# Gated three-branch transformer block with attention, convolution and final norm

A Trainium2 kernel in raw Bass, and a series of changes to it. Each change is traced through the code, then its result is given.

The weights arrive as a stream of units through a three-slot ring: Sync loads raw, the Scalar engine writes the float32r high part, the Vector engine writes the low part, and the Tensor engine multiplies high and low parts into one of three PSUM banks. Eight heads produce three branch results each, which the Scalar queue stores from y_a and y_b (y_c is the same tile) to y_dram. The first of sixteen merge blocks reloads the branch results as y_hi and y_lo; each block gates and adds them, and all merged blocks but the last go through m_dram; the output projection adds the residual and applies a final norm. The four inner scopes are opened and closed in turn, so their SBUF tiles share addresses. Order between engines comes only from semaphores such as lo_done, pe_used, evac_done and y_stored.

## The inputs

The reference program's inputs, by name, type and shape:

~~~text
x: float32 [1, 512, 2048]
norm_g: float32 [1, 2048]
w_in: float32 [1, 2048, 24576]
gate_b: float32 [1, 6144]
lambda_q1: float32 [1, 64]
lambda_k1: float32 [1, 64]
lambda_q2: float32 [1, 64]
lambda_k2: float32 [1, 64]
subln_g: float32 [1, 128]
conv_w: float32 [1, 3, 1024]
w_branch_a: float32 [1, 1024, 2048]
w_branch_b: float32 [1, 1024, 2048]
w_branch_c: float32 [1, 1024, 2048]
w_out: float32 [1, 2048, 2048]
final_g: float32 [2048]
~~~

## The kernel

This version passes the check below. Parts that the changes do not touch are left out, as marked.

~~~python
import math
from contextlib import ExitStack
import concourse.bass as bass
from concourse import mybir
P = 128
D = 2048
T = 512
KT = D // P
HEADS = 8
HU = 8 * P
RING = 3
NBLK1, NBLK2, NBLK3 = 18, 6, 16
NHU1, NHU2 = 36, 9
W1 = HEADS * NHU1
W2 = KT * NHU2
W3 = 2 * NBLK3
LAM_INIT = 0.8 - 0.6 * math.exp(-0.3 * 0)
EPS = 1e-6
FAR = 1e30
SCALE_A = 64 ** -0.5
SCALE_B = 128 ** -0.5
C_MA, C_M0, C_M12, C_ID, C_ONE, C_SL = 0, 512, 512 + 515, 1283, 1283 + 128, 1283 + 256
C_END = C_SL + 4 * HEADS
S_G, S_GB, S_SUB, S_CONV, S_FG = 0, 16, 64, 65, 89
S_END = 105
Y_ITEMS = [1, 2, 2, 2, 2, 2, 1, 0, 0]
M_ITEMS = [0, 0, 0, 0, 2, 2, 1, 2, 1]
N_Y, N_M = 12, 8
AQ, AK, AV, AZ, Q0, K0, Q1, K1, Q2, K2, V0, V1, V2, BZ, CB, CC, CX, CZ = range(NBLK1)
def first_merged_ring():
    ticks, y = [], 0
    for t in range(NHU2):
        items = [("y", y + m) for m in range(Y_ITEMS[t])]
        y += Y_ITEMS[t]
        ticks.append(items + [("w", W1 + RING + t)])
    return ticks
def last_merged_ring():
    ticks, m = [], 0
    for t in range(NHU2):
        ticks.append([("w", W1 + (KT - 1) * NHU2 + RING + t)] + [("m", m + x) for x in range(M_ITEMS[t])])
        m += M_ITEMS[t]
    return ticks
R_FIRST = W1 + RING
R_LAST = W1 + N_Y + (KT - 1) * NHU2 + RING
PLACE = {x: R_FIRST + n for n, x in enumerate(x for tick in first_merged_ring() for x in tick)}
PLACE |= {x: R_LAST + n for n, x in enumerate(x for tick in last_merged_ring() for x in tick)}
R_OUT = R_LAST + NHU2 + N_M
SPLIT = [AQ, AK, Q0, K0]
STAGED = SPLIT + [AV, V0, V1, V2]
TURN_P, TURN_V = [5, 8, 11, 14], [7, 10, 13]
TURN_SPLIT = [0, 1, 2, 3, 4, 5, 7, 8, 11, 14]
SPLIT_AT = (0, 8, 10)
FIRST_UNITS = [(0, 0), (1, 0), (0, 1), (1, 1)]
X_LOADS = [(0, 1), (1, 1)] + [(k, 2) for k in range(2, KT, 2)]
SQ_VECTOR, SQ_SCALAR = [9, 10], list(range(11, KT))
SQ_POOL = [k for k in range(KT) if k not in SQ_VECTOR + SQ_SCALAR]
X_ADDS = len(SQ_VECTOR + SQ_SCALAR)
BY_POOL = [3, 7, 11, 15]
BY_VECTOR = [k for k in range(KT) if k not in BY_POOL]
def program(nc, wst, x_t, cols_d, lam_d, const_d, out_d):
    f32, f32r = mybir.dt.float32, mybir.dt.float32r
    ALU, ACT, AX = mybir.AluOpType, mybir.ActivationFunctionType, mybir.AxisListType
    y_dram = nc.dram_tensor("y_dram", (3 * HEADS, P, T), f32, kind="Internal").ap()
    m_dram = nc.dram_tensor("m_dram", (KT, P, T), f32, kind="Internal").ap()
    with ExitStack() as ctx:
        def sb_in(c):
            return lambda name, shape, dt=f32: c.enter_context(nc.sbuf_tensor(name, shape, dt))
        def sem(name):
            return ctx.enter_context(nc.semaphore(name))
        sb = sb_in(ctx)
        act_hi, act_lo = sb("act_hi", [P, KT, T], f32r), sb("act_lo", [P, KT, T], f32r)
        raw = [sb(f"raw{i}", [P, HU]) for i in range(RING)]
        w_hi = [sb(f"w_hi{i}", [P, HU], f32r) for i in range(RING)]
        w_lo = [sb(f"w_lo{i}", [P, HU], f32r) for i in range(RING)]
        rstd = sb("rstd", [P, T])
        cols = sb("cols", [P, S_END])
        eps = sb("eps", [P, 1])
        lam_col = sb("lam_col", [P, 1])
        gsub = sb("gsub", [P, 1])
        ones = sb("ones", [P, P])
        ident = sb("ident", [P, P])
        with ExitStack() as c1:
            s1 = sb_in(c1)
            y_b, y_a = s1("y_b", [P, T]), s1("y_a", [P, T])
            y_c = y_b
            masks = s1("masks", [P, C_ID])
            slopes = s1("slopes", [P, 4 * HEADS])
            slope = s1("slope", [P, 4])
            taps = s1("taps", [P, 3])
            lam_in = s1("lam_in", [1, 4 * 64])
            lam_w = s1("lam_w", [1, 2 * 64])
            lam_s = s1("lam_s", [1, 8])
            nmax, sums, rsum = s1("nmax", [P, 2]), s1("sums", [P, 2]), s1("rsum", [P, 2])
            small_words = 2 * T + C_ID + 4 * HEADS + 7 + 6 * 64 + 8 + 6 + 64
            stage = [s1(f"stage{n}", [P, T]) for n in range(2)]
            z = s1("z", [P, T])
            cb, cc, cx = s1("cb", [P, T]), s1("cc", [P, T]), s1("cx", [P, T])
            blk = {b: stage[b % 2] for b in STAGED} | {AZ: z, BZ: z, CZ: z, CB: cb, CC: cc, CX: cx}
            for b in (Q1, K1, Q2, K2):
                blk[b] = s1(f"qk{b}", [P, T])
            qk_hi = {b: s1(f"qk_hi{b}", [P, T], f32r) for b in SPLIT}
            qk_lo = {b: s1(f"qk_lo{b}", [P, T], f32r) for b in SPLIT}
            v_hi, v_lo = s1("v_hi", [P, 4, P], f32r), s1("v_lo", [P, 4, P], f32r)
            v_g = {g: s1(f"v_g{g}", [P, 4, P]) for g in (1, 2)}
            pt_hi, pt_lo = s1("pt_hi", [P, 16 * P], f32r), s1("pt_lo", [P, 16 * P], f32r)
            pt_g = s1("pt_g", [P, 2, 4, P])
            sq_hi, sq_lo = s1("sq_hi", [P, T], f32r), s1("sq_lo", [P, T], f32r)
            ones_r = s1("ones_r", [P, P], f32r)
            th, tmp_a, o_a = s1("th", [P, T]), s1("tmp_a", [P, T]), s1("o_a", [P, T])
            sq_a, inv_a = th, tmp_a
            sc, pr = s1("sc", [P, 2 * T]), s1("pr", [P, 6 * P])
            u = s1("u", [P, T + 2])
            sc_a = sc[:, :].rearrange("p (m q) -> p m q", m=2)
            pt_a = [t[:, :].rearrange("p (n q) -> p n q", n=4) for t in (pt_hi, pt_lo)]
            pt_b = [t[:, :].rearrange("p (n c b) -> p n c b", n=4, c=4) for t in (pt_hi, pt_lo)]
        with ExitStack() as c0:
            s0 = sb_in(c0)
            s0("below", [P, small_words])
            x_raw = s0("x_raw", [P, KT, T])
            xacc, xacc_pool = s0("xacc", [P, T]), s0("xacc_pool", [P, T])
        with ExitStack() as c2:
            s2 = sb_in(c2)
            gate = [s2(f"gate{b}", [P, T]) for b in range(3)]
            merged = s2("merged", [P, T])
            y_hi, y_lo = s2("y_hi", [P, 3 * HEADS, T], f32r), s2("y_lo", [P, 3 * HEADS, T], f32r)
        with ExitStack() as c3:
            s3 = sb_in(c3)
            s3("kept", [P, 4 * T])
            res = s3("res", [P, KT, T])
            rsq = [s3(f"rsq{i}", [P, T]) for i in range(RING)]
            racc = s3("racc", [P, T])
            frstd = s3("frstd", [P, T])
            fcol = s3("fcol", [P, 4])
        pb = [ctx.enter_context(nc.psum_tensor(f"proj{i}", [P, T], f32)) for i in range(RING)]
        sc_ps = [ctx.enter_context(nc.psum_tensor(f"sc_ps{i}", [P, T], f32)) for i in range(2)]
        tr_ps = [ctx.enter_context(nc.psum_tensor(f"tr_ps{i}", [P, T], f32)) for i in range(2)]
        o_ps = ctx.enter_context(nc.psum_tensor("o_ps", [P, T], f32))
        cols_in, lam_ones_in, const_in = sem("cols_in"), sem("lam_ones_in"), sem("const_in")
        x_in = [sem(f"x_in{i}") for i in range(len(X_LOADS))]
        res_in = sem("res_in")
        raw_in = [sem(f"raw_in{i}") for i in range(RING)]
        y_stored = [sem(f"y_stored{b}") for b in range(3)]
        m_stored = sem("m_stored")
        out_stored = sem("out_stored")
        hi_done, lo_done, pe_used = sem("hi_done"), sem("lo_done"), sem("pe_used")
        evac_done = sem("evac_done")
        xh_done, xl_done = sem("xh_done"), sem("xl_done")
        xsq_done, xacc_add, ss_done, std_done = sem("xsq_done"), sem("xacc_add"), sem("ss_done"), sem("std_done")
        pool_sq, pool_add = sem("pool_sq"), sem("pool_add")
        sq_split = sem("sq_split")
        qh_done, ql_done, t_hi = sem("qh_done"), sem("ql_done"), sem("t_hi")
        m15_hi, m15_lo = sem("m15_hi"), sem("m15_lo")
        lam_sum, lam_exp, lam_set, lam_bc = sem("lam_sum"), sem("lam_exp"), sem("lam_set"), sem("lam_bc")
        s_ready, s_free = sem("s_ready"), sem("s_free")
        t_ready, t_free = sem("t_ready"), sem("t_free")
        o_ready, o_free = sem("o_ready"), sem("o_free")
        biased, exp_done, p_ready = sem("biased"), sem("exp_done"), sem("p_ready")
        th_ready, sq_ready, sd_ready, y_ready = sem("th_ready"), sem("sq_ready"), sem("sd_ready"), sem("y_ready")
        gate_done, m_ready = sem("gate_done"), sem("m_ready")
        rsq_done, racc_done, rg_done = sem("rsq_done"), sem("racc_done"), sem("rg_done")
        fcol_done, frstd_ps, frstd_done, fin_ready = sem("fcol_done"), sem("frstd_ps"), sem("frstd_done"), sem("fin_ready")
        fin_pool = sem("fin_pool")
        dve_step = sem("dve_step")
        block = ctx.enter_context(nc.Block())
        def natural(ap):
            return ap
        def by_class(ap):
            return ap.rearrange("p (b c) -> p c b", c=4)
        def as_class(ap):
            return ap.rearrange("p (c b) -> p c b", c=4)
        @block.sync
        def _(sp):
            def load_w(slot, n):
                src = wst[n, :, :] if isinstance(n, int) else wst[bass.ds(n, 1), :, :].rearrange("o p f -> p (o f)")
                sp.dma_start(raw[slot][:, :], src).then_inc(raw_in[slot], 16)
            def load_pair(slot, dram, item):
                sp.dma_start(raw[slot][:, :].rearrange("p (t q) -> p t q", t=2),
                             dram[2 * item:2 * item + 2, :, :].rearrange("t p q -> p t q")).then_inc(raw_in[slot], 16)
            sp.dma_start(cols[:, :], cols_d).then_inc(cols_in, 16)
            for g, (k, n) in enumerate(X_LOADS):
                if k in SPLIT_AT:
                    load_w(SPLIT_AT.index(k), SPLIT_AT.index(k))
                sp.dma_start(x_raw[:, k:k + n, :], x_t[k:k + n, :, :].rearrange("k p t -> p k t")).then_inc(x_in[g], 16)
            sp.dma_start(masks[:, :], const_d[:, 0:C_ID]).then_inc(const_in, 16)
            sp.dma_start(ident[:, :], const_d[:, C_ID:C_ID + P]).then_inc(const_in, 16)
            sp.dma_start(slopes[:, :], const_d[:, C_SL:C_END]).then_inc(const_in, 16)
            with sp.Fori(1, W1 // RING + 1) as i:
                for s in range(RING):
                    sp.wait_ge(lo_done, RING * i + s - RING + 1)
                    load_w(s, RING * i + s)
            for b in range(2):
                sp.wait_ge(y_stored[b], 16 * (HEADS + 1))
            r = W1 + RING
            for kind, n in [x for tick in first_merged_ring() for x in tick]:
                sp.wait_ge(lo_done, r - RING + 1)
                if kind == "y":
                    if n == N_Y - 1:
                        sp.wait_ge(y_stored[2], 16 * (HEADS + 1))
                    load_pair(r % RING, y_dram, n)
                else:
                    load_w(r % RING, n)
                r += 1
            n0 = W1 + NHU2 + RING
            with sp.Fori(0, (KT - 2) * NHU2 // RING) as i:
                for s in range(RING):
                    sp.wait_ge(lo_done, RING * i + (r + s - RING + 1))
                    load_w((r + s) % RING, RING * i + (n0 + s))
            r += (KT - 2) * NHU2
            for kind, n in [x for tick in last_merged_ring() for x in tick]:
                sp.wait_ge(lo_done, r - RING + 1)
                if kind == "m" and n < N_M - 1:
                    sp.wait_ge(m_stored, 16 * (2 * n + 3))
                    load_pair(r % RING, m_dram, n)
                elif kind == "m":
                    sp.wait_ge(m_stored, 16 * KT)
                    sp.dma_start(raw[r % RING][:, 0:T], m_dram[KT - 2, :, :]).then_inc(raw_in[r % RING], 16)
                else:
                    load_w(r % RING, n)
                r += 1
            n0 = W1 + W2 + RING
            left = W3 - RING
            with sp.Fori(0, left // RING) as i:
                for s in range(RING):
                    sp.wait_ge(lo_done, RING * i + (r + s - RING + 1))
                    load_w((r + s) % RING, RING * i + (n0 + s))
            for s in range(left - left % RING, left):
                sp.wait_ge(lo_done, r + s - RING + 1)
# ... lines 228 to 245 left out
            def add_squares(m, s):
                pool.wait_ge(rsq_done, 3 * m + (2 + s))
                pool.wait_ge(racc_done, 3 * m + (1 + s))
                nc.gpsimd.tensor_tensor(racc[:, :], racc[:, :], rsq[(1 + s) % RING][:, :], ALU.add).then_inc(racc_done, 1)
# ... lines 250 to 258 left out
        def _(pe):
            pe.sem_inc(pe_used, RING)
            def three(out, w_h, w_l, a_h, a_l, first, last):
                nc.tensor.matmul(out, w_h, a_h, start=first, stop=False)
                nc.tensor.matmul(out, w_h, a_l, start=False, stop=False)
                return nc.tensor.matmul(out, w_l, a_h, start=False, stop=last)
            def multiply(bank, slot, m_hi, m_lo, k0, first, last, fresh=False):
                for k in range(8):
                    if fresh:
                        pe.wait_ge(xl_done, k0 + k + 1)
                    ws = slice(k * P, (k + 1) * P)
                    end = three(pb[bank][:, :], w_hi[slot][:, ws], w_lo[slot][:, ws], m_hi[:, k0 + k, :],
                                m_lo[:, k0 + k, :], first and k == 0, last and k == 7)
                end.then_inc(pe_used, 1)
            def scaled(i, b):
                pe.wait_ge(evac_done, NBLK1 * i + (RING + b + 1))
            def split_ready(i, b):
                pe.wait_ge(ql_done, len(SPLIT) * i + (SPLIT.index(b) + 1))
# ... lines 277 to 286 left out
            def turn(i, idx, tiles):
                pe.wait_ge(t_free, 16 * i + (idx + 1))
                for n, tile in enumerate(tiles):
                    end = nc.tensor.transpose(tr_ps[idx % 2][:, n * P:(n + 1) * P], tile, ident[:, :])
                end.then_inc(t_ready, 1)
            def probs_a(i, q):
                pe.wait_ge(p_ready, 8 * i + (q + 1))
                turn(i, 1 + q, [pr[:, n * P:(n + 1) * P] for n in range(q + 1)])
            def values_a(i):
                pe.wait_ge(t_free, 16 * i + (2 + 5))
                pe.wait_ge(o_free, 2 * i + 1)
                for n in range(4):
                    end = three(o_ps[:, n * P:T], v_hi[:, n, :], v_lo[:, n, :], pt_a[0][:, n, n * P:T],
                                pt_a[1][:, n, n * P:T], n == 0, n == 3)
                end.then_inc(o_ready, 1)
            def squares_a(i):
                pe.wait_ge(sq_split, i + 1)
                pe.wait_ge(s_free, 9 * i + 5)
                nc.tensor.matmul(sc_ps[0][:, :], ones_r[:, :], sq_hi[:, :], start=True, stop=False)
                nc.tensor.matmul(sc_ps[0][:, :], ones_r[:, :], sq_lo[:, :], start=False, stop=True).then_inc(s_ready, 1)
# ... lines 307 to 317 left out
            def probs_b(i, c):
                pe.wait_ge(p_ready, 8 * i + (5 + c))
                turn(i, TURN_P[c], [pr[:, n * P:(n + 1) * P] for n in range(4)])
                turn(i, TURN_P[c] + 1, [pr[:, n * P:(n + 1) * P] for n in range(4, 6)])
# ... lines 322 to 333 left out
            def quarter(tile):
                return [tile[:, n * P:(n + 1) * P] for n in range(4)]
# ... lines 336 to 381 left out
            blocks(0, 2)
            with pe.Fori(1, HEADS) as i:
                blocks(i, 0)
            def merge_block(evac, ready, y_needed=(0, 0, 0)):
# ... lines 386 to 390 left out
                for b in range(3):
# ... lines 392 to 395 left out
                    multiply(b, (6 + b) % RING, y_hi, y_lo, 8 * b, True, True)
            evac0 = NBLK1 * HEADS
            merge_block(evac0, [W1 + t + 1 if t < RING else PLACE["w", W1 + t] + 1 for t in range(NHU2)],
                        [PLACE["y", 4 * b + 3] + 1 for b in range(3)])
            with pe.Fori(1, KT - 1) as j:
                merge_block(NBLK2 * j + evac0, [NHU2 * j + (W1 + N_Y + t + 1) for t in range(NHU2)])
            n_last = W1 + (KT - 1) * NHU2
            merge_block(NBLK2 * (KT - 1) + evac0,
                        [n_last + N_Y + t + 1 if t < RING else PLACE["w", n_last + t] + 1 for t in range(NHU2)])
            evac0 += NBLK2 * KT
            n0 = W1 + W2
            def out_block(bank, slot, evac, ready):
                pe.wait_ge(evac_done, evac + 1)
                for half in range(2):
                    for sem_, value in ready[half]:
                        pe.wait_ge(sem_, value)
                    multiply(bank, (slot + half) % RING, act_hi, act_lo, 8 * half, half == 0, half == 1)
            out_block(0, 0, evac0, [[(lo_done, PLACE["w", n0] + 1), (lo_done, PLACE["m", 3] + 1)],
                                    [(lo_done, PLACE["w", n0 + 1] + 1), (lo_done, PLACE["m", 7] + 1), (m15_lo, 1)]])
            def out_round(m):
                for s in range(3):
                    at = [R_OUT + 2 * s + half for half in range(2)]
                    ready = [[(lo_done, 6 * m + x)] for x in at]
                    out_block((1 + s) % RING, (2 + 2 * s) % RING, 3 * m + (evac0 + 1 + s), ready)
# ... lines 420 to 436 left out
        def _(act):
# ... lines 438 to 440 left out
            for b in range(3):
                act.sem_inc(y_stored[b], 16)
            act.sem_inc(m_stored, 16)
            def split_hi(slot_raw, slot_w, used, loads):
                act.wait_ge(raw_in[slot_raw], 16 * loads)
                act.wait_ge(pe_used, used)
                nc.scalar.activation(w_hi[slot_w][:, :], raw[slot_raw][:, :], ACT.Copy).then_inc(hi_done, 1)
            def split_hi_pair(slot_raw, dst, item, loads):
                act.wait_ge(raw_in[slot_raw], 16 * loads)
                nc.scalar.activation(dst[:, 2 * item:2 * item + 2, :].rearrange("p t q -> p (t q)"),
                                     raw[slot_raw][:, :], ACT.Copy).then_inc(hi_done, 1)
            def split_1(i, t):
                split_hi(t % RING, t % RING, NHU1 * i + (t + RING + 1), (NHU1 // RING) * i + (t // RING + 2))
            def square_x(k):
                act.wait_ge(xl_done, k + 1)
                nc.scalar.activation(x_raw[:, k, :], x_raw[:, k, :], ACT.Square).then_inc(xsq_done, 1)
# ... lines 457 to 469 left out
            def root_of_mean():
                act.wait_ge(ss_done, 1)
                nc.scalar.activation(rstd[:, :], o_ps[:, :], ACT.Sqrt, scale=1.0 / D, bias=eps[:, :]).then_inc(std_done, 1)
            def exps(i, idx, tile, spans, scale):
                act.wait_ge(biased, 8 * i + (idx + 1))
                for m, (lo, hi) in enumerate(spans):
                    end = nc.scalar.activation(tile[:, lo:hi], tile[:, lo:hi], ACT.Exp, scale=scale,
                                               bias=nmax[:, m:m + 1], accum_out=sums[:, m:m + 1])
                end.then_inc(exp_done, 1)
            def turned(i, idx, dst, n):
                assert idx in TURN_SPLIT
                act.wait_ge(t_ready, 16 * i + (idx + 1))
                nc.scalar.activation(dst, tr_ps[idx % 2][:, 0:n * P].rearrange("p (n q) -> p n q", n=n),
                                     ACT.Copy).then_inc(t_hi, 1)
            def split_block(i, w):
                act.wait_ge(evac_done, NBLK1 * i + (RING + w + 1))
                nc.scalar.activation(qk_hi[w][:, :], blk[w][:, :], ACT.Copy).then_inc(qh_done, 1)
            def tanh_half(i, w):
                act.wait_ge(evac_done, NBLK1 * i + (RING + w + 1))
                nc.scalar.activation(th[:, :], blk[w][:, :], ACT.Tanh, scale=0.5).then_inc(th_ready, 1)
            def store_y(i, b, tile):
                act.dma_start(y_dram[bass.ds(i + HEADS * b, 1), :, :].rearrange("o p q -> p (o q)"), tile[:, :]).then_inc(y_stored[b], 16)
            def head(i):
                fresh = isinstance(i, int)
                for w in range(NBLK1):
# ... lines 495 to 528 left out
                    if w == 9:
                        act.wait_ge(y_ready, 2 * i + 1)
                        store_y(i, 0, y_a)
                    if w == 15:
                        act.wait_ge(o_free, 2 * i + 3)
                        store_y(i, 1, y_b)
                    if w == CZ:
                        act.wait_ge(y_ready, 2 * i + 2)
                        store_y(i, 2, y_c)
            head(0)
            with act.Fori(1, HEADS) as i:
                head(i)
            def tanh_gate(done, b, col):
                act.wait_ge(evac_done, done)
                nc.scalar.activation(gate[b][:, :], gate[b][:, :], ACT.Tanh, scale=0.5, bias=col).then_inc(gate_done, 1)
            evac0 = NBLK1 * HEADS + RING
            r = W1 + RING
            for t, tick in enumerate(first_merged_ring()):
# ... lines 547 to 587 left out
            def split_3(m, t):
                a, b = r + 2 + t, n + 2 + t
                split_hi(a % RING, b % RING, 6 * m + (b + 1), 2 * m + (a // RING + 1))
            def square_out(evac, k, s, rounds):
# ... lines 592 to 601 left out
                nc.scalar.activation(x_k, x_k, ACT.Copy, scale=g_k).then_inc(rg_done, 1)
            evac1 = NBLK1 * HEADS + NBLK2 * KT + RING
            for t in range(2):
                a, b = r + t, n + t
                split_hi(a % RING, b % RING, b + 1, a // RING + 1)
            square_out(evac1 + 1, 0, 0, None)
            def out_round(m, splits):
                for s in range(3):
                    for half in range(2):
                        if 2 * s + half < splits:
                            split_3(m, 2 * s + half)
                    k = 3 * m + (1 + s)
                    square_out(3 * m + (evac1 + 2 + s), k, (1 + s) % RING,
                               None if isinstance(m, int) and k < RING else 3 * m + (s - 1))
# ... lines 616 to 627 left out
        def _(dve):
            steps = {"base": 0, "n": 0, "i": 0, "per": 0}
            def link(ins):
                steps["n"] += 1
                ins.then_inc(dve_step, 1)
                done = steps["base"] + steps["n"]
                dve.wait_ge(dve_step, steps["per"] * steps["i"] + done if steps["per"] else done)
            def enter(i, per):
                steps.update(i=i, per=per, base=steps["base"] + steps["n"], n=0)
            def leave(count):
                assert steps["n"] == steps["per"], steps
                steps.update(base=steps["base"] + steps["per"] * count, n=0, i=0, per=0)
# ... lines 640 to 645 left out
            def split_lo(slot_raw, slot_w, hi):
                dve.wait_ge(hi_done, hi)
                tt(w_lo[slot_w][:, :], raw[slot_raw][:, :], w_hi[slot_w][:, :].bitcast(f32), ALU.subtract).then_inc(lo_done, 1)
            def split_lo_pair(slot_raw, lo, hi_part, item, hi):
                dve.wait_ge(hi_done, hi)
                tt(lo[:, 2 * item:2 * item + 2, :].rearrange("p t q -> p (t q)"), raw[slot_raw][:, :],
                   hi_part[:, 2 * item:2 * item + 2, :].rearrange("p t q -> p (t q)").bitcast(f32), ALU.subtract).then_inc(lo_done, 1)
            def split_1(i, t):
                split_lo(t % RING, t % RING, NHU1 * i + (t + RING + 1))
            def x_low(k):
                dve.wait_ge(xh_done, k + 1)
                stt(act_lo[:, k, :], x_raw[:, k, :], cols[:, S_G + k:S_G + k + 1], act_hi[:, k, :].bitcast(f32),
                    ALU.mult, ALU.subtract).then_inc(xl_done, 1)
# ... lines 659 to 691 left out
            def reciprocal_root():
                dve.wait_ge(std_done, 1)
                nc.vector.memset(u[:, 0:2], 0.0)
                nc.vector.tensor_copy(ones_r[:, :], ones[:, :])
                link(nc.vector.reciprocal(rstd[:, :], rstd[:, :]))
                dve.wait_ge(lam_bc, 1)
                nc.vector.tensor_copy(lam_col[:, :], tr_ps[0][:, 0:1])
# ... lines 699 to 718 left out
            def norm_a(i, q):
                n = P * (q + 1)
                dve.wait_ge(exp_done, 8 * i + (q + 1))
                link(nc.vector.reciprocal(rsum[:, :], sums[:, :]))
                link(tt(rsum[:, 1:2], rsum[:, 1:2], lam_col[:, :], ALU.mult))
                link(ts(tmp_a[:, 0:n], sc_a[:, 1, 0:n], rsum[:, 1:2], None, ALU.mult))
                stt(pr[:, 0:n], sc_a[:, 0, 0:n], rsum[:, 0:1], tmp_a[:, 0:n], ALU.mult, ALU.subtract).then_inc(p_ready, 1)
# ... lines 726 to 738 left out
            def norm_b(i, c):
                dve.wait_ge(exp_done, 8 * i + (5 + c))
                link(nc.vector.reciprocal(rsum[:, 0:1], sums[:, 0:1]))
                ts(pr[:, :], sc[:, 0:6 * P], rsum[:, 0:1], None, ALU.mult).then_inc(p_ready, 1)
            def turned(i, idx, hi_part, dst, n):
                dve.wait_ge(t_hi, len(TURN_SPLIT) * i + (TURN_SPLIT.index(idx) + 1))
                tt(dst, tr_ps[idx % 2][:, 0:n * P].rearrange("p (n q) -> p n q", n=n), hi_part.bitcast(f32),
                   ALU.subtract).then_inc(t_free, 1)
            def turned_whole(i, idx, dst, n):
                dve.wait_ge(t_ready, 16 * i + (idx + 1))
                nc.vector.tensor_copy(dst, tr_ps[idx % 2][:, 0:n * P].rearrange("p (n q) -> p n q", n=n)).then_inc(t_free, 1)
            def split_block(i, w):
                dve.wait_ge(qh_done, len(SPLIT) * i + (SPLIT.index(w) + 1))
                tt(qk_lo[w][:, :], blk[w][:, :], qk_hi[w][:, :].bitcast(f32), ALU.subtract).then_inc(ql_done, 1)
            def silu(i, idx, w):
                dve.wait_ge(th_ready, 3 * i + (idx + 1))
                link(stt(blk[w][:, :], th[:, :], 1.0, blk[w][:, :], ALU.add, ALU.mult))
            def head(i):
                fresh = isinstance(i, int)
                link(nc.vector.tensor_copy(slope[:, :], slopes[:, bass.ds(4 * i, 4)]))
                link(nc.vector.tensor_copy(taps[:, :], cols[:, bass.ds(3 * i + S_CONV, 3)]))
                for w in range(NBLK1):
                    if 3 <= w < 7:
                        norm_a(i, w - 3)
                    if 11 <= w < 15:
                        norm_b(i, w - 11)
                    if not (fresh and w < 2):
                        split_1(i, 2 * w)
                    if fresh and w == 0:
                        split_1(i, 1)
                        split_1(i, 2)
                        reciprocal_root()
                    if w == 4:
                        silu(i, 0, AZ)
                    if w == 12:
                        turned(i, TURN_V[0], v_hi[:, :, :], v_lo[:, :, :], 4)
                    if w in (13, 14):
                        turned_whole(i, TURN_V[w - 12], v_g[w - 12][:, :, :], 4)
                    if w == 14:
                        silu(i, 1, BZ)
                    if w == 9:
                        dve.wait_ge(sd_ready, i + 1)
                        link(nc.vector.reciprocal(inv_a[:, :], inv_a[:, :]))
                        link(stt(o_a[:, :], o_a[:, :], gsub[:, :], inv_a[:, :], ALU.mult, ALU.mult))
                        dve.wait_ge(y_stored[0], 16 * i + 16)
                        stt(y_a[:, :], o_a[:, :], 0.5, blk[AZ][:, :], ALU.mult, ALU.mult).then_inc(y_ready, 1)
                    scale_block(i, w)
                    if not (fresh and w == 0):
                        split_1(i, 2 * w + 1)
                    if w in SPLIT:
                        split_block(i, w)
                    if 2 <= w < 6:
                        bias_a(i, w - 2)
                    if 10 <= w < 14:
                        bias_b(i, w - 10)
                    if w == 3:
                        turned(i, 0, v_hi[:, :, :], v_lo[:, :, :], 4)
                    if 3 <= w < 7:
                        q = w - 3
                        turned(i, 1 + q, *[t[:, 0:q + 1, q * P:(q + 1) * P] for t in pt_a], q + 1)
                    if 11 <= w < 15:
                        c = w - 11
                        turned(i, TURN_P[c], *[t[:, :, c, :] for t in pt_b], 4)
                        turned_whole(i, TURN_P[c] + 1, pt_g[:, :, c, :], 2)
                    if w == 7:
                        dve.wait_ge(o_ready, 2 * i + 1)
                        nc.vector.tensor_copy(o_a[:, :], o_ps[:, :]).then_inc(o_free, 1)
                        dve.wait_ge(sq_ready, i + 1)
                        tt(sq_lo[:, :], sq_a[:, :], sq_hi[:, :].bitcast(f32), ALU.subtract).then_inc(sq_split, 1)
                    if w == 8:
                        dve.wait_ge(s_ready, 9 * i + 5)
                        ts(sq_a[:, :], sc_ps[0][:, :], 1.0 / P, EPS, ALU.mult, ALU.add).then_inc(s_free, 1)
                    if w == 15:
                        dve.wait_ge(o_ready, 2 * i + 2)
                        dve.wait_ge(y_stored[1], 16 * i + 16)
                        dve.wait_ge(y_stored[2], 16 * i + 16)
                        stt(y_b[:, :].rearrange("p (b c) -> p b c", c=4), o_ps[:, :].rearrange("p (c b) -> p b c", c=4), 0.5,
                            blk[BZ][:, :].rearrange("p (b c) -> p b c", c=4), ALU.mult, ALU.mult).then_inc(o_free, 1)
                    if w == CX:
                        dve.wait_ge(evac_done, NBLK1 * i + (RING + CX + 1))
                        link(tt(u[:, 2:T + 2], blk[CC][:, :], blk[CX][:, :], ALU.mult))
                        link(ts(blk[CC][:, :], u[:, 2:T + 2], taps[:, 2:3], None, ALU.mult))
                        link(stt(blk[CC][:, :], u[:, 1:T + 1], taps[:, 1:2], blk[CC][:, :], ALU.mult, ALU.add))
                        link(stt(blk[CC][:, :], u[:, 0:T], taps[:, 0:1], blk[CC][:, :], ALU.mult, ALU.add))
                        link(tt(blk[CC][:, :], blk[CC][:, :], blk[CB][:, :], ALU.mult))
                    if w == CZ:
                        silu(i, 2, CZ)
                        dve.wait_ge(y_stored[2], 16 * i + 16)
                        dve.wait_ge(y_stored[1], 16 * i + 32)
                        stt(y_c[:, :], blk[CC][:, :], 0.5, blk[CZ][:, :], ALU.mult, ALU.mult).then_inc(y_ready, 1)
            dve.wait_ge(const_in, 16 * 3)
            before = steps["n"]
            head(0)
            links = steps["n"] - before - 1
            with dve.Fori(1, HEADS) as i:
                enter(i - 1, links)
                head(i)
                leave(HEADS - 1)
            def merge(j, t, used, gates):
                if t in (1, 3, 5):
                    b = t // 2
                    dve.wait_ge(pe_used, used)
                    tt(gate[b][:, :], pb[b][:, :], rstd[:, :], ALU.mult).then_inc(evac_done, 1)
                if t >= 6:
                    b = t - 6
                    dve.wait_ge(pe_used, used)
                    dve.wait_ge(gate_done, gates)
                    stt(gate[b][:, :], gate[b][:, :], 1.0, pb[b][:, :], ALU.add, ALU.mult).then_inc(evac_done, 1)
                    if b == 1:
                        dve.wait_ge(evac_done, NBLK2 * j + (NBLK1 * HEADS + RING + 5))
                        link(tt(gate[0][:, :], gate[0][:, :], gate[1][:, :], ALU.add))
                    if b == 2:
                        dve.wait_ge(evac_done, NBLK2 * j + (NBLK1 * HEADS + RING + 6))
                        dve.wait_ge(m_stored, 16 * j + 16)
                        tt(merged[:, :], gate[0][:, :], gate[2][:, :], ALU.add).then_inc(m_ready, 1)
            n_last = W1 + (KT - 1) * NHU2
            r = W1 + RING
            for t, tick in enumerate(first_merged_ring()):
                for kind, n in tick:
                    if kind == "y":
                        split_lo_pair(r % RING, y_lo, y_hi, n, r + 1)
                    else:
                        split_lo(r % RING, n % RING, r + 1)
                    r += 1
                if t == 1:
                    for b in range(3):
                        dve.wait_ge(y_stored[b], 16 * (HEADS + 1))
                merge(0, t, W1 + RING + t + 1, 3)
            with dve.Fori(1, KT - 1) as j:
                enter(j - 1, 1)
                for t in range(NHU2):
                    split_lo(t % RING, t % RING, NHU2 * j + (W1 + N_Y + RING + t + 1))
                    merge(j, t, NHU2 * j + (W1 + RING + t + 1), 3 * j + 3)
                leave(KT - 2)
            r = R_LAST
            for t, tick in enumerate(last_merged_ring()):
                if t >= 6:
                    merge(KT - 1, t, n_last + RING + t + 1, 3 * KT)
                for kind, n in tick:
                    if kind == "w":
                        split_lo(r % RING, n % RING, r + 1)
                    elif n < N_M - 1:
                        split_lo_pair(r % RING, act_lo, act_hi, n, r + 1)
                    else:
                        dve.wait_ge(hi_done, r + 1)
                        tt(act_lo[:, KT - 2, :], raw[r % RING][:, 0:T], act_hi[:, KT - 2, :].bitcast(f32),
                           ALU.subtract).then_inc(lo_done, 1)
                    r += 1
                if t < 6:
                    merge(KT - 1, t, n_last + RING + t + 1, 3 * KT)
            dve.wait_ge(m15_hi, 1)
            tt(act_lo[:, KT - 1, :], merged[:, :], act_hi[:, KT - 1, :].bitcast(f32), ALU.subtract).then_inc(m15_lo, 1)
            r, n = R_OUT, W1 + W2 + RING
            def add_residual(used, bank, blk_i):
                dve.wait_ge(pe_used, used)
                x_i = res[:, blk_i, :] if isinstance(blk_i, int) else res[:, bass.ds(blk_i, 1), :].rearrange("p o q -> p (o q)")
                stt(x_i, pb[bank][:, :], 0.5, x_i, ALU.mult, ALU.add).then_inc(evac_done, 1)
            for t in range(2):
                split_lo((r + t) % RING, (n + t) % RING, r + t + 1)
            dve.wait_ge(res_in, 16)
            add_residual(n + 2, 0, 0)
            def out_round(m, splits):
                for s in range(3):
                    for half in range(2):
                        t = 2 * s + half
                        if t < splits:
                            split_lo((r + 2 + t) % RING, (n + 2 + t) % RING, 6 * m + (r + 2 + t + 1))
                    add_residual(6 * m + (n + 2 + 2 * s + 2), (1 + s) % RING, 3 * m + (1 + s))
            with dve.Fori(0, 4) as m:
                out_round(m, 6)
            out_round(4, 3)
            dve.wait_ge(std_done, 2)
            nc.vector.reciprocal(fcol[:, :], fcol[:, :]).then_inc(fcol_done, 1)
            dve.wait_ge(frstd_done, 1)
            for k in BY_VECTOR:
                tt(res[:, k, :], res[:, k, :], frstd[:, :], ALU.mult).then_inc(fin_ready, 1)
def kernel(**inputs):
    import numpy as np
    import concourse.bacc as bacc
    from concourse.bass_utils import run_bass_kernel_spmd
    def get(name):
        return np.ascontiguousarray(inputs[name])
    const = np.zeros((P, C_END), np.float32)
    p = np.arange(P)[:, None]
    dist = p + (T - P) - np.arange(T)[None, :]
    const[:, C_MA:C_MA + T] = np.where(dist >= 0, dist, FAR)
    dist = 4 * p + 3 - np.arange(515)[None, :]
    const[:, C_M0:C_M0 + 515] = np.where((dist >= 0) & (dist <= 128), dist, FAR)
    dist = 4 * (p - np.arange(P)[None, :])
    const[:, C_M12:C_M12 + P] = np.where(dist >= 0, dist, FAR)
    const[:, C_M12 + P:C_M12 + 2 * P] = np.where((dist >= 0) & (dist % 16 == 0), dist, FAR)
    const[:, C_ID:C_ID + P] = np.eye(P)
    const[:, C_ONE:C_ONE + P] = 1.0
    slopes = 2.0 ** (-8.0 * np.arange(1, 4 * HEADS + 1) / (4 * HEADS))
    for h in range(HEADS):
        const[:, C_SL + 4 * h] = -slopes[h] / SCALE_A
        for g in range(3):
            const[:, C_SL + 4 * h + 1 + g] = -slopes[HEADS + g * HEADS + h] / SCALE_B
    def units(w, half):
        return w[half * 8 * P:(half + 1) * 8 * P].reshape(8, P, -1, P).transpose(2, 1, 0, 3).reshape(-1, P, HU)
    w_in = get("w_in")[0]
    wi = [units(w_in, half) for half in range(2)]
    wb = [units(get(f"w_branch_{x}")[0], 0) for x in "abc"]
    wo = [units(get("w_out")[0], half) for half in range(2)]
    nb = HEADS
    order = [0, nb, 2 * nb, 3 * nb]
    b0 = 4 * nb
    order += [b0, b0 + nb, b0 + 3 * nb, b0 + 4 * nb, b0 + 6 * nb, b0 + 7 * nb]
    order += [b0 + 2 * nb, b0 + 5 * nb, b0 + 8 * nb, b0 + 9 * nb]
    c0 = b0 + 10 * nb
    order += [c0, c0 + nb, c0 + 2 * nb, c0 + 3 * nb]
    g0 = c0 + 4 * nb
    wst = np.empty((W1 + W2 + W3, P, HU), np.float32)
    n = 0
    for h in range(HEADS):
        for b in order:
            for half in range(2):
                wst[n] = wi[half][b + h]
                n += 1
    for n_first, (w, half) in enumerate(FIRST_UNITS):
        wst[n_first] = wi[half][order[w]]
    for j in range(KT):
        for b in range(3):
            for half in range(2):
                wst[n] = wi[half][g0 + b * KT + j]
                n += 1
        for b in range(3):
            wst[n] = wb[b][j]
            n += 1
    for j in range(NBLK3):
        for half in range(2):
            wst[n] = wo[half][j]
            n += 1
    x_t = np.ascontiguousarray(get("x")[0].T).reshape(KT, P, T)
    cols = np.concatenate([
        get("norm_g")[0].reshape(KT, P).T,
        get("gate_b")[0].reshape(3, KT, P).transpose(2, 1, 0).reshape(P, 48),
        get("subln_g")[0].reshape(P, 1),
        get("conv_w")[0].reshape(3, HEADS, P).transpose(2, 1, 0).reshape(P, 24),
        get("final_g").reshape(KT, P).T], axis=1)
    lam = np.stack([get(f"lambda_{x}")[0] for x in ("q1", "k1", "q2", "k2")]).reshape(1, 256)
    arrays = {"wst": wst, "x_t": x_t, "cols_d": np.ascontiguousarray(cols), "lam_d": lam, "const_d": const}
    nc = bacc.Bacc("TRN2", target_bir_lowering=False, num_devices=1)
    args = [nc.dram_tensor(k, a.shape, mybir.dt.from_np(a.dtype), kind="ExternalInput").ap() for k, a in arrays.items()]
    args.append(nc.dram_tensor("out_0", (KT, P, T), mybir.dt.float32, kind="ExternalOutput").ap())
    program(nc, *args)
    r = run_bass_kernel_spmd(nc, [arrays], core_ids=[0])
    return r.results[0]["out_0"].reshape(D, T).T.reshape(1, T, D)
~~~

## The check

Each version is built for the chip and then run in the instruction-level simulator with its race detector on. The run must end, and the outputs must be finite and agree with the reference within bounds. A version can fail by a data race (a PSUM bank conflict among them), a semaphore race, a deadlock, NaN or inf, wrong values, a read of memory that it has not written, or a refusal by the build. The simulator fills memory that was never written with NaN and refuses most reads of bytes that still belong to an earlier tile.

## Change 1, to the kernel above

~~~diff
--- before.py
+++ after.py
@@ -91,7 +91,7 @@
             lam_w = s1("lam_w", [1, 2 * 64])
             lam_s = s1("lam_s", [1, 8])
             nmax, sums, rsum = s1("nmax", [P, 2]), s1("sums", [P, 2]), s1("rsum", [P, 2])
-            small_words = 2 * T + C_ID + 4 * HEADS + 7 + 6 * 64 + 8 + 6 + 64
+            small_words = C_ID + 4 * HEADS + 7 + 6 * 64 + 8 + 6 + 64
             stage = [s1(f"stage{n}", [P, T]) for n in range(2)]
             z = s1("z", [P, T])
             cb, cc, cx = s1("cb", [P, T]), s1("cc", [P, T]), s1("cx", [P, T])
~~~

The change drops 2 * T from small_words, so that x_raw, xacc and xacc_pool start 1024 words lower while the first scope keeps its layout. Two things are to be checked: whether xacc and xacc_pool are finished with before the tiles now sharing their bytes are written, and whether x_raw stays clear of masks, slopes and the other small tiles for as long as it is in use.

With `small_words` at 1784, `x_raw` covers words 1784 to 9975, `xacc` 9976 to 10487 and `xacc_pool` 10488 to 10999. The latter two share bytes with `qk_lo`, which starts near word 9912. The Vector engine writes `qk_lo` in `split_block`, first at w = 0, after `reciprocal_root()` has waited for std_done; `root_of_mean` raises that only after ss_done, when the sum is in `o_ps`. That place is ordered.

The small tiles did not move: `y_b` and `y_a` fill words 0 to 1023, `masks` 1024 to 2306, and `lam_in` about 2346 to 2601. `x_raw[:, 1, :]` is words 2296 to 2807, so on partition 0 it lies over `lam_in`. Sync issues its x loads with no `wait_ge` anywhere before them, so the second x load is ordered against no load of the lambda inputs. The Trainium skill's page "DMA: Bandwidth & Descriptors" says that only a waited completion semaphore orders two DMAs.

The `masks` load also hits `x_raw` without a wait, but Sync issues it after all the x loads. The unordered write over `lam_in` is met first.

Verdict: it fails with a data race.

Result: the version failed with a data race.

~~~text
RaceCondition: Single-core race (core 0)
WRITE(x_raw) without proper synchronization with prior op WRITE(lam_in) that updates lam_ones_in to 16, but this WRITE only waited on lam_ones_in >= 0. Both are SDMA packets (numbered per (queue, engine) ring, over the whole run, in the order their producers registered them): prior is packets on HWDGE queue of Activation (qActDynamicHW) engines 0 (#0 on engine 0); current is packets on HWDGE queue of SP (qSPDynamicHW) engines 0,1,2,3,4,5,6,7,8,9,10,11,12,13,14,15 (#3 on engine 0): different DMA queues, and nothing but a waited semaphore orders packets across queues. Remedy: wait the earlier DM [cut]
[cut]
~~~

## Change 2, to the kernel above

~~~diff
--- before.py
+++ after.py
@@ -860,9 +860,6 @@
                     else:
                         split_lo(r % RING, n % RING, r + 1)
                     r += 1
-                if t == 1:
-                    for b in range(3):
-                        dve.wait_ge(y_stored[b], 16 * (HEADS + 1))
                 merge(0, t, W1 + RING + t + 1, 3)
             with dve.Fori(1, KT - 1) as j:
                 enter(j - 1, 1)
~~~

The change removes the Vector engine's wait on the three y_stored semaphores after the splits of tick 1 in the first merged block. Two things are to be checked: whether the last head's store of y_c has finished reading y_b before merge writes gate[0], and whether completion of the last store from y_a reaches the Vector engine by another chain before merge writes gate[1].

`y_b` is the first tile of its scope and `gate[0]` the first of scope `c2`, so both hold words 0 to 511. y_stored[2] starts at 16 and gains 16 per head; the last `store_y(i, 2, y_c)`, with i = 7, takes it from 128 to 144. The Vector engine's own wait in that head, `dve.wait_ge(y_stored[2], 16 * i + 16)`, asks for 128, which head 6's store supplies. `merge` at t = 1 then waits for pe_used >= 293, a count of multiplies, and writes `gate[0]`. The splits of ticks 0 and 1 handle y0 to y2, loaded after y_stored[0] and y_stored[1] only; Sync waits for y_stored[2] at item 11, in tick 6. The Scalar engine issued the store earlier, but issue is not completion.

`y_a` and `gate[1]` share words 512 to 1023. Sync waits for y_stored[0] >= 144 before the first y load; that load raises raw_in, `split_hi_pair` raises hi_done, and the Vector engine waits on it in tick 0. `gate[1]` is written at t = 3, so this place is ordered.

At tick 1, `gate[0]` can overwrite `y_b` while the store is still reading it.

Verdict: it fails with a data race.

Result: the version failed with a data race.

~~~text
RaceCondition: Single-core race (core 0)
WRITE(gate0) without proper synchronization with prior op READ(y_b) that updates y_stored2 to 144, but this WRITE only waited on y_stored2 >= 128. The prior op is SDMA packets on HWDGE queue of Activation (qActDynamicHW) engines 0,1,2,3,4,5,6,7,8,9,10,11,12,13,14,15 (#25 on engine 0).
Prior Instruction I-4398 : ACT DMACopy out=[dt.float32@y_dram_set:R[Activation_tmp_4396][[512, 128], [1, 512]], R64[Activation_bcreg1_lo:Activation_bcreg1_hi]] in=[dt.float32@y_b_set:[[512, 128], [1, 512]], R64[Activation_bcreg1_lo:Activation_bcreg1_hi]] queue=qActDynamicHW mode=Copy oob_is_err=True cce_op=AluOpType.bypass single_packet=False ant_dge_precooked=True  update:S[y_stored2]+=16
[cut]
~~~

## Change 3, to the kernel above

~~~diff
--- before.py
+++ after.py
@@ -23,8 +23,8 @@
 C_END = C_SL + 4 * HEADS
 S_G, S_GB, S_SUB, S_CONV, S_FG = 0, 16, 64, 65, 89
 S_END = 105
-Y_ITEMS = [1, 2, 2, 2, 2, 2, 1, 0, 0]
-M_ITEMS = [0, 0, 0, 0, 2, 2, 1, 2, 1]
+Y_ITEMS = [2, 2, 2, 1, 2, 1, 1, 1, 0]
+M_ITEMS = [0, 0, 0, 0, 2, 2, 2, 2, 0]
 N_Y, N_M = 12, 8
 AQ, AK, AV, AZ, Q0, K0, Q1, K1, Q2, K2, V0, V1, V2, BZ, CB, CC, CX, CZ = range(NBLK1)
 def first_merged_ring():
@@ -81,8 +81,6 @@
         ident = sb("ident", [P, P])
         with ExitStack() as c1:
             s1 = sb_in(c1)
-            y_b, y_a = s1("y_b", [P, T]), s1("y_a", [P, T])
-            y_c = y_b
             masks = s1("masks", [P, C_ID])
             slopes = s1("slopes", [P, 4 * HEADS])
             slope = s1("slope", [P, 4])
@@ -91,7 +89,7 @@
             lam_w = s1("lam_w", [1, 2 * 64])
             lam_s = s1("lam_s", [1, 8])
             nmax, sums, rsum = s1("nmax", [P, 2]), s1("sums", [P, 2]), s1("rsum", [P, 2])
-            small_words = 2 * T + C_ID + 4 * HEADS + 7 + 6 * 64 + 8 + 6 + 64
+            small_words = C_ID + 4 * HEADS + 7 + 6 * 64 + 8 + 6 + 64
             stage = [s1(f"stage{n}", [P, T]) for n in range(2)]
             z = s1("z", [P, T])
             cb, cc, cx = s1("cb", [P, T]), s1("cc", [P, T]), s1("cx", [P, T])
@@ -109,6 +107,8 @@
             th, tmp_a, o_a = s1("th", [P, T]), s1("tmp_a", [P, T]), s1("o_a", [P, T])
             sq_a, inv_a = th, tmp_a
             sc, pr = s1("sc", [P, 2 * T]), s1("pr", [P, 6 * P])
+            y_a, y_b = s1("y_a", [P, T]), s1("y_b", [P, T])
+            y_c = y_b
             u = s1("u", [P, T + 2])
             sc_a = sc[:, :].rearrange("p (m q) -> p m q", m=2)
             pt_a = [t[:, :].rearrange("p (n q) -> p n q", n=4) for t in (pt_hi, pt_lo)]
@@ -860,9 +860,6 @@
                     else:
                         split_lo(r % RING, n % RING, r + 1)
                     r += 1
-                if t == 1:
-                    for b in range(3):
-                        dve.wait_ge(y_stored[b], 16 * (HEADS + 1))
                 merge(0, t, W1 + RING + t + 1, 3)
             with dve.Fori(1, KT - 1) as j:
                 enter(j - 1, 1)
@@ -872,8 +869,6 @@
                 leave(KT - 2)
             r = R_LAST
             for t, tick in enumerate(last_merged_ring()):
-                if t >= 6:
-                    merge(KT - 1, t, n_last + RING + t + 1, 3 * KT)
                 for kind, n in tick:
                     if kind == "w":
                         split_lo(r % RING, n % RING, r + 1)
@@ -884,8 +879,7 @@
                         tt(act_lo[:, KT - 2, :], raw[r % RING][:, 0:T], act_hi[:, KT - 2, :].bitcast(f32),
                            ALU.subtract).then_inc(lo_done, 1)
                     r += 1
-                if t < 6:
-                    merge(KT - 1, t, n_last + RING + t + 1, 3 * KT)
+                merge(KT - 1, t, n_last + RING + t + 1, 3 * KT)
             dve.wait_ge(m15_hi, 1)
             tt(act_lo[:, KT - 1, :], merged[:, :], act_hi[:, KT - 1, :].bitcast(f32), ALU.subtract).then_inc(m15_lo, 1)
             r, n = R_OUT, W1 + W2 + RING
~~~

The change moves y_a and y_b between pr and u, shrinks small_words, reorders y and m items, drops the Vector engine's y_stored waits, and runs every last-block merge after its tick's splits. Two things are to be checked: whether ticks 6 to 8 finish their splits without needing a later merge, and whether the last y_c store from y_b finishes before y_lo writes reach those bytes.

In the last block each weight of ticks 6 to 8 reuses the slot of unit n_last + t, a multiply of `y_hi` and `y_lo` into `pb[0]` to `pb[2]`. Those units' own weights were split in ticks 3 to 5, and the same banks' gate results were read by `merge` at t = 1, 3 and 5. The m loads need at most m_stored >= 256, which is the initial 16 plus the stores of blocks 0 to 14. No split of these ticks waits for a merge of ticks 6 to 8.

Everything before `y_a` moved down 1024 words, so `y_b` starts near word 23096. `y_lo` starts at 14336, and item 8 writes `y_lo[:, 16:18, :]`, words 22528 to 23551, over part of `y_b`. Item 8 falls in tick 4. `split_lo_pair` waits only for hi_done, behind a load that needed y_stored[0] and y_stored[1]; Sync waits for y_stored[2] only at item 11, in tick 7. The Vector engine's last wait on y_stored[2], in head 7, is for 128, while the final y_c store raises it to 144. The write of `y_lo` can thus land while that store still reads `y_b`.

Verdict: it fails with a data race.

Result: the version failed with a data race.

~~~text
RaceCondition: Single-core race (core 0)
WRITE(y_lo) without proper synchronization with prior op READ(y_b) that updates y_stored2 to 144, but this WRITE only waited on y_stored2 >= 128. The prior op is SDMA packets on HWDGE queue of Activation (qActDynamicHW) engines 0,1,2,3,4,5,6,7,8,9,10,11,12,13,14,15 (#25 on engine 0).
Prior Instruction I-4398 : ACT DMACopy out=[dt.float32@y_dram_set:R[Activation_tmp_4396][[512, 128], [1, 512]], R64[Activation_bcreg1_lo:Activation_bcreg1_hi]] in=[dt.float32@y_b_set:[[512, 128], [1, 512]], R64[Activation_bcreg1_lo:Activation_bcreg1_hi]] queue=qActDynamicHW mode=Copy oob_is_err=True cce_op=AluOpType.bypass single_packet=False ant_dge_precooked=True  update:S[y_stored2]+=16
[cut]
~~~
